# A change to a kernel

A Trainium2 kernel in Tile for eight cores. Each change is traced through the code before it is run; then its result is given, and at the end why.

## The inputs

From the reference program:

~~~python
D_MODEL = 2048
BATCH = 1
SEQ = 256
DEPTH = 1
CHUNK = 64
H_A = 8
DK_A = 128
DV_A = 128
D_A = H_A * DK_A
H_B = 8
DH_B = 128
D_B = H_B * DH_B
N_PAST_CHUNKS = 8
BAND = N_PAST_CHUNKS + 1
REL_FUTURE = CHUNK - 1
REL_PAST = 2 * CHUNK - 1
N_REL = REL_FUTURE + REL_PAST + 1
D_FF = -(-8 * D_MODEL // (3 * 256)) * 256
N_IN = 4 * D_A + 3 * D_B + 2 * D_MODEL
EPS = 1e-6
kernel_name = "hybrid_hgrn2_chunkattn_gated_block"
_drawn_inputs = setup_float32
def setup_float32(seed: int = 0) -> dict:
    key = jax.random.key(0)
    ks = jax.random.split(key, 16)
    f32 = jnp.float32
    def nrm(k, shape, scale):
        return jax.random.normal(k, shape, f32) * scale
    return {
        "x": nrm(ks[0], (BATCH, SEQ, D_MODEL), 1.0),
        "w_in": nrm(ks[1], (DEPTH, D_MODEL, N_IN), D_MODEL ** -0.5),
        "b_gate": nrm(ks[2], (DEPTH, 2 * D_MODEL), 0.02),
        "norm_mix": 1.0 + nrm(ks[3], (DEPTH, D_MODEL), 0.02),
        "norm_ffn": 1.0 + nrm(ks[4], (DEPTH, D_MODEL), 0.02),
        "hgrn_lb_logits": nrm(ks[5], (DEPTH + 1, D_A), 0.5),
        "hgrn_out_gain": 1.0 + nrm(ks[6], (DEPTH, D_A), 0.02),
        "q_gain": 1.0 + nrm(ks[7], (DEPTH, DH_B), 0.02),
        "k_gain": 1.0 + nrm(ks[8], (DEPTH, DH_B), 0.02),
        "rel_bias": nrm(ks[9], (DEPTH, H_B, N_REL), 0.1),
        "w_proj_a": nrm(ks[10], (DEPTH, D_A, D_MODEL), D_A ** -0.5),
        "w_proj_b": nrm(ks[11], (DEPTH, D_B, D_MODEL), D_B ** -0.5),
        "w_out": nrm(ks[12], (DEPTH, D_MODEL, D_MODEL), D_MODEL ** -0.5),
        "w_ffn_in": nrm(ks[13], (DEPTH, D_MODEL, 2 * D_FF), D_MODEL ** -0.5),
        "w_ffn_out": nrm(ks[14], (DEPTH, D_FF, D_MODEL), D_FF ** -0.5),
    }
def setup_float32(seed=0):
    import zlib
    import numpy as np
    out = dict(_drawn_inputs(seed))
    spreads = {}
    factors = {'b_gate': 8.0,
     'norm_mix': 5.508,
     'norm_ffn': 16.623,
     'hgrn_lb_logits': 2.881,
     'hgrn_out_gain': 7.943,
     'q_gain': 8.0,
     'k_gain': 8.0,
     'rel_bias': 24.472}
    for name, (base, spread) in spreads.items():
        noise = np.random.default_rng([zlib.crc32(name.encode()), seed]).standard_normal(out[name].shape)
        drawn = base * np.exp(spread * noise) if base else spread * noise
        out[name] = __import__('jax').numpy.asarray(drawn.astype(out[name].dtype))
    for name, factor in factors.items():
        out[name] = (out[name] * factor).astype(out[name].dtype)
    return out
def setup_inputs():
    return {k: jnp.asarray(v).astype(jnp.bfloat16) for k, v in setup_float32(0).items()}
~~~

## The kernel

This version passes the check below.

~~~python
import numpy as np
import ml_dtypes
from concourse import bass, mybir
ACT = mybir.ActivationFunctionType
OP = mybir.AluOpType
BF = mybir.dt.bfloat16
F32 = mybir.dt.float32
I32 = mybir.dt.int32
AX = mybir.AxisListType
GROUPS = [list(range(8))]
EIGHT = ("core_a", "core_b", "hbm")
EPS = 1e-6
D = 2048
KT = 16
FH = 704
SYNC = mybir.DependencyInfo(mybir.DependencyClass.Sync, mybir.DependencyReason.DATA)
LEVELS = (128, 64, 32, 16, 8, 4, 2, 1)
C_ID, C_J, C_MASK, C_BLK = 0, 128, 256, 448
def input_shard_spec():
    return {
        "norm_ffn": (None, EIGHT),
        "hgrn_lb_logits": (None, EIGHT),
        "hgrn_out_gain": (None, EIGHT),
        "rel_bias": (None, EIGHT, None),
        "w_proj_a": (None, None, EIGHT),
        "w_proj_b": (None, None, EIGHT),
        "w_out": (None, None, EIGHT),
        "w_ffn_out": (None, None, EIGHT),
    }
def _constants():
    c = np.zeros((128, 576), np.float32)
    c[:, C_ID : C_ID + 128] = np.eye(128)
    c[:, C_J : C_J + 128] = np.eye(128)[::-1]
    s = (np.arange(128) % 32)[:, None]
    t = np.arange(32)[None, :]
    for j, b in enumerate((16, 8, 4, 2, 1)):
        ok = (s // (2 * b) == t // (2 * b)) & (s % (2 * b) < b) & (t % (2 * b) >= b)
        c[:, C_MASK + 32 * j : C_MASK + 32 * j + 32] = ok
    c[:, C_MASK + 160 : C_MASK + 192] = s == t
    c[:, C_BLK : C_BLK + 128] = (np.arange(128)[:, None] // 32) == (np.arange(128)[None, :] // 32)
    return c.astype(ml_dtypes.bfloat16)
def kernel(tc, ins, outs):
    nc = tc.nc
    V, S, P, T, Q = nc.vector, nc.scalar, nc.gpsimd, nc.tensor, nc.sync
    out = outs[0]
    consts = nc.inline_tensor(_constants(), name="consts_tab")
    relx = nc.dram_tensor("relx", [384], BF)
    with (
        tc.sbuf_pool(name="sb", bufs=1) as sb,
        tc.psum_pool(name="psA", bufs=4) as psA,
        tc.psum_pool(name="psB", bufs=4) as psB,
        tc.manual_schedule(engines={mybir.EngineType.PE, mybir.EngineType.SP, mybir.EngineType.DVE, mybir.EngineType.Activation, mybir.EngineType.Pool}),
    ):
        def bank(pool=psA):
            return pool.tile([128, 512], F32, name="bank", tag="bank")
        def bankb():
            return bank(psB)
        def tl(shape, dt, name, tag=None):
            return sb.tile(shape, dt, name=name, tag=tag or name)
        cst = tl([128, 576], BF, "cst")
        zid = tl([128, 384], BF, "zid")
        ones = tl([128, 1], BF, "ones")
        ident = cst[:, C_ID : C_ID + 128]
        anti = cst[:, C_J : C_J + 128]
        mask = cst[:, C_MASK : C_MASK + 192]
        blk = cst[:, C_BLK : C_BLK + 128]
        w_fq = tl([128, KT, 256], BF, "w_fq", "s_fq")
        w_qk = tl([128, KT, 256], BF, "w_qk", "s_b")
        w_v = tl([128, 8, 256], BF, "w_v")
        w_ig = tl([128, KT, 256], BF, "w_ig", "s_ig")
        w_g = tl([128, KT, 512], BF, "w_g", "s_g")
        w_pa = tl([128, 8, 256], BF, "w_pa")
        w_pb = tl([128, 8, 256], BF, "w_pb")
        w_o = tl([128, KT, 256], BF, "w_o")
        w_fhi = tl([128, KT, 2, 320], BF, "w_fhi")
        w_half = tl([128, KT, 2, 64], BF, "w_half", "s_half")
        w_flo = tl([128, KT, 2, 384], BF, "w_flo")
        x_own = tl([128, 2, 256], BF, "x_own")
        x_sb = tl([128, 2, D], BF, "x_sb", "s_x")
        hT = tl([128, KT, 256], BF, "hT", "s_h")
        rmix = tl([16, 128], BF, "rmix")
        rows = tl([16, 128], BF, "rows")
        gmix = tl([128, 16], F32, "gmix")
        cols = tl([128, 16], F32, "cols")
        onesf = tl([128, 256], F32, "onesf")
        mhalf = tl([128, 4], F32, "mhalf")
        V.memset(rows[:], 0.0)
        V.memset(mhalf[:], -0.5)
        V.memset(onesf[:], 1.0)
        V.memset(ones[:], 1.0)
        V.memset(zid[:], 0.0)
        def rpow(dst, src):
            P.tensor_tensor(dst, src, mhalf[:, 0 : src.shape[-1]], OP.pow)
        snd = [[tl([128, 8, 128], BF, f"snd{i}{h}") for h in range(2)] for i in range(3)]
        for h in range(2):
            V.memset(snd[0][h][:], 0.0)
        order = []
        depth = [4]
        def load(dst, src, after=None):
            n = depth[0]
            i = Q.dma_start(out=dst, in_=src).ins
            for dep in ([order[-n].name] if len(order) >= n else []) + ([after.name] if after else []):
                tc.add_manual_dep(i, dep, SYNC, reason="load order")
            order.append(i)
            return i
        xv = ins["x"][0].rearrange("(h p) d -> p h d", p=128)
        for c in range(4):
            load(x_sb[:, :, 512 * c : 512 * c + 512], xv[:, :, 512 * c : 512 * c + 512])
            if c == 0:
                Q.dma_start(out=cst[:, 0:128], in_=consts[:, 0:128])
                Q.dma_start(out=rmix[:], in_=ins["norm_mix"][0, :].rearrange("(k p) -> k p", p=128))
        tc.keep_in_program_order(S.preload_act_table_set("natural_log_exp_and_others"))
        P.dma_start(out=rows[6:8], in_=ins["hgrn_lb_logits"][:, :])
        P.dma_start(out=rows[8:9], in_=ins["q_gain"][:, :])
        P.dma_start(out=rows[9:10], in_=ins["k_gain"][:, :])
        P.dma_start(out=rows[0:2], in_=ins["norm_ffn"][0, :].rearrange("(k p) -> k p", p=128))
        pid_q = nc.sync.partition_id()
        pid_p = nc.gpsimd.partition_id()
        pid_s = nc.scalar.partition_id()
        pid_v = nc.vector.partition_id()
        pid_t = nc.tensor.partition_id()
        rel_row = tl([1, 384], BF, "rel_row")
        gain_bc = tl([128, 128], BF, "gain_bc")
        for j in range(2):
            P.dma_start(
                out=rows[2 + 2 * j : 4 + 2 * j],
                in_=ins["b_gate"][0, bass.ds(pid_p * 256 + D * j, 256)].rearrange("(k p) -> k p", p=128),
            )
        P.dma_start(out=rel_row[:, 64:255], in_=ins["rel_bias"][0, :, :])
        P.dma_start(out=cst[:, 128:576], in_=consts[:, 128:576])
        P.dma_start(out=gain_bc[:], in_=ins["hgrn_out_gain"][0, :].partition_broadcast(128))
        wi = ins["w_in"][0].rearrange("(k p) n -> p k n", p=128)
        def load_pair(dst, ks, col, after=None):
            for k in ks:
                load(dst[:, k : k + 4], wi[:, k : k + 4, bass.ds(pid_q * 256 + col, 256)], after)
                after = None
        def load_gates(j, ks, after=None):
            for k in ks:
                load(
                    w_g[:, k : k + 4, 256 * j : 256 * j + 256],
                    wi[:, k : k + 4, bass.ds(pid_q * 256 + 7168 + D * j, 256)],
                    after,
                )
                after = None
        K4 = range(0, KT, 4)
        load_pair(w_fq, K4, 0)
        load_pair(w_qk, K4, 4096)
        load_pair(w_ig, K4[:2], 2048)
        for h in range(2):
            P.memset(snd[1][h][:], 0.0)
        def load_proj():
            for w, nm in ((w_pb, "w_proj_b"), (w_pa, "w_proj_a")):
                for k in range(0, 8, 4):
                    load(w[:, k : k + 4], ins[nm][0].rearrange("(k p) n -> p k n", p=128)[:, k : k + 4])
        def load_out(ks, after=None):
            for k in ks:
                load(w_o[:, k : k + 4], ins["w_out"][0].rearrange("(k p) n -> p k n", p=128)[:, k : k + 4], after)
                after = None
        wf = ins["w_ffn_in"][0].rearrange("(r e p) n -> p e r n", e=2, p=128)
        def load_ffn(hi, ks, after):
            t, c0, w = (w_fhi, 384, 320) if hi else (w_flo, 0, 384)
            n = ks.step
            for k in ks:
                for u in range(2):
                    load(t[:, k : k + n, u], wf[:, k // 8, k % 8 : k % 8 + n, bass.ds(pid_q * FH + 5632 * u + c0, w)], after)
                    after = None
        def warm(n):
            p = bank()
            for _ in range(n):
                T.matmul(p[:, 0:384], zid[:, 0:128], zid[:], start=True, stop=True)
        warm(3)
        pc = bankb()
        T.matmul(pc[:, 0:16], rmix[:], ident[0:16, 0:16], start=True, stop=True)
        V.tensor_copy(gmix[:], pc[:, 0:16])
        ss8 = tl([128, 2, 5], F32, "ss8")
        V.memset(ss8[:, :, 4:5], EPS)
        ss = tl([128, 2], F32, "ss")
        rstd = tl([128, 2], F32, "rstd")
        junk = tl([128, D], BF, "junk", "s_E")
        diag = tl([128, 256], F32, "diag")
        R = tl([128, 256], F32, "R")
        hbg = tl([128, 4], F32, "hbg")
        lb = tl([128, 8], F32, "lb")
        qk = tl([128, 1], F32, "qk")
        G = tl([128, 256], BF, "G")
        c1, lc2 = lb[:, 1:2], lb[:, 3:4]
        pqk = [bank() for _ in range(2)]
        def project_qk(ks):
            for k in ks:
                for h in range(2):
                    T.matmul(pqk[h][:, 0:256], hT[:, k, 128 * h : 128 * h + 128], w_qk[:, k], start=k == 0, stop=k == KT - 1)
        for c in range(4):
            for h in range(2):
                S.activation(junk[:, 512 * c : 512 * c + 512], x_sb[:, h, 512 * c : 512 * c + 512], ACT.Square, scale=D**-0.5, accum_out=ss8[:, h, c : c + 1])
        def transpose(c):
            if c == 3:
                V.reduce_sum(ss[:], ss8[:], axis=AX.X)
                rpow(rstd[:], ss[:])
            for h in range(2):
                pt = bankb()
                for j in range(4):
                    k = 4 * c + j
                    T.matmul(pt[:, 128 * j : 128 * j + 128], x_sb[:, h, 128 * k : 128 * k + 128], ident, start=True, stop=True)
                hs = slice(128 * h, 128 * h + 128)
                V.tensor_tensor(
                    hT[:, 4 * c : 4 * c + 4, hs],
                    pt[:].rearrange("p (k t) -> p k t", k=4),
                    gmix[:, 4 * c : 4 * c + 4].unsqueeze(2).to_broadcast([128, 4, 128]),
                    OP.mult,
                )
        def project_f(ks):
            for k in ks:
                for a in range(2):
                    T.matmul(pf[a][:, 0:256], w_fq[:, k, 128 * a : 128 * a + 128], hT[:, k], start=k == 0, stop=k == KT - 1)
        pf = [bank() for _ in range(2)]
        transpose(0)
        warm(2)
        transpose(1)
        warm(2)
        project_f(range(0, 4))
        transpose(2)
        project_f(range(4, 8))
        transpose(3)
        project_f(range(8, 12))
        T.matmul(pc[:, 16:32], rows[:], ident[0:16, 0:16], start=True, stop=True)
        project_f(range(12, KT))
        for h in range(2):
            V.tensor_scalar(diag[:, 128 * h : 128 * h + 128], ident, rstd[:, h : h + 1], None, OP.mult)
        P.tensor_copy(x_own[:], x_sb[:, :, bass.ds(pid_p * 256, 256)])
        for h in range(2):
            P.memset(snd[2][h][:], 0.0)
        trow = tl([1, 128], BF, "trow")
        srow = tl([1, 128], BF, "srow")
        def misc():
            V.tensor_copy(zid[:, 128:256], ident)
            V.memset(trow[:], 0.0)
            V.memset(srow[:], 0.0)
            V.memset(trow[:, 0:64], 1.0)
            V.memset(srow[:, 64:128], -1e30)
            V.tensor_copy(rel_row[:, 0:64], rel_row[:, 64:65].to_broadcast([1, 64]))
            V.tensor_copy(rel_row[:, 255:384], rel_row[:, 254:255].to_broadcast([1, 129]))
            P.dma_start(out=relx[:].rearrange("(o n) -> o n", o=1), in_=rel_row[:])
        def tables():
            V.tensor_copy(cols[:], pc[:, 16:32])
            V.tensor_tensor(lb[:, 0:1], cols[:, 7:8], cols[:, 6:7], OP.subtract)
            S.activation(lb[:, 0:1], lb[:, 0:1], ACT.Exp)
            V.tensor_tensor(qk[:], cols[:, 8:9], cols[:, 9:10], OP.mult)
            V.tensor_scalar(hbg[:], cols[:, 2:6], 0.5, None, OP.mult)
            V.tensor_scalar(lb[:, 0:1], lb[:, 0:1], 1.0, None, OP.add)
            V.tensor_scalar(qk[:], qk[:], 128.0**0.5, None, OP.mult)
            V.reciprocal(lb[:, 1:2], lb[:, 0:1])
            V.tensor_scalar(lb[:, 2:3], lb[:, 1:2], -1.0, 1.0, OP.mult, OP.add)
            V.tensor_scalar(lb[:, 2:3], lb[:, 2:3], 1e-30, None, OP.max)
        def scale_rows():
            pR = bankb()
            for h in range(2):
                w = slice(128 * h, 128 * h + 128)
                T.matmul(pR[:, w], onesf[:, 0:128], diag[:, w], start=True, stop=True)
            S.copy(R[:], pR[:, 0:256])
        x_in = tl([128, 2, 256], F32, "x_in")
        e_in = tl([128, 2, 256], F32, "e_in")
        l_in = tl([128, 2, 256], F32, "l_in")
        lf = tl([128, 256], F32, "lf")
        b = tl([128, 256], F32, "b")
        k_ = tl([128, 256], BF, "k_")
        q_ = tl([128, 256], BF, "q_")
        d = tl([128, 8, 256], F32, "d", "s_x")
        E_ = tl([128, 8, 256], BF, "E", "s_E")
        qke = tl([128, 16, 256], BF, "qke", "s_qk")
        qe, ke = qke[:, 0:8], qke[:, 8:16]
        natB = tl([128, 2, 256], BF, "natB")
        natI = tl([128, 2, 256], BF, "natI")
        natV = tl([128, 256], BF, "natV")
        def sides(ap, B):
            v = ap.rearrange("p (n w) -> p n w", w=2 * B)
            return v[:, :, 0:B], v[:, :, B : 2 * B]
        def level_diff(ls, p1, p2):
            for l in ls:
                B = LEVELS[l]
                bl, br = sides(b[:], B)
                dl, dr = sides(d[:, l], B)
                mid = bl[:, :, B - 1 : B].to_broadcast([128, 128 // B, B])
                (P if B in p1 else V).tensor_tensor(dl, mid, bl, OP.subtract)
                (P if B in p2 else V).tensor_tensor(dr, br, mid, OP.subtract)
        def level_mult(dst, src, l0, l1):
            n = l1 - l0
            V.tensor_tensor(dst[:, l0:l1], E_[:, l0:l1], src[:].unsqueeze(1).to_broadcast([128, n, 256]), OP.mult)
        def project(w):
            p = [bank() for _ in range(2)]
            n = w.shape[-1]
            for k in range(KT):
                for h in range(2):
                    T.matmul(p[h][:, 0:n], hT[:, k, 128 * h : 128 * h + 128], w[:, k], start=k == 0, stop=k == KT - 1)
                if k % 4 == 3 and k < KT - 1:
                    yield
            result["nat"] = p
        def sender(i, z, eng_pid, shift=0):
            return rcv[i][:].rearrange("p h (z s) f -> p h z s f", z=2)[:, :, z, bass.ds((eng_pid // 2 + 4 - shift) % 4, 1)]
        def half_major(ap):
            return ap.rearrange("p (h o f) -> p h o f", h=2, o=1)
        def hgrn_in(z):
            V.tensor_tensor(half_major(x_in[:, z]), sender(0, 1 - z, pid_v), half_major(R[:]), OP.mult)
            S.activation(e_in[:, z], x_in[:, z], ACT.Exp, scale=-1.0)
        def hgrn_f():
            V.tensor_scalar(e_in[:, 0], e_in[:, 0], 1e30, None, OP.min)
            S.activation(l_in[:, 0], e_in[:, 0], ACT.Ln, bias=onesf[:, 0:1])
            S.activation(lf[:], e_in[:, 0], ACT.Ln, bias=onesf[:, 0:1], scale=c1)
            V.tensor_scalar(e_in[:, 1], e_in[:, 1], 1e30, None, OP.min)
            V.tensor_tensor(lf[:], lf[:], l_in[:, 0], OP.subtract)
            V.tensor_tensor_scan(b[:], onesf[:], lf[:], 0.0, OP.mult, OP.add)
            V.tensor_tensor(e_in[:, 0], x_in[:, 0], l_in[:, 0], OP.add)
        def hgrn_kq():
            S.activation(k_[:], e_in[:, 0], ACT.Exp, scale=-1.0, bias=lc2)
            S.activation(l_in[:, 1], e_in[:, 1], ACT.Ln, bias=onesf[:, 0:1])
            S.activation(l_in[:, 1], l_in[:, 1], ACT.Exp, scale=-1.0)
            V.tensor_tensor(q_[:], x_in[:, 1], l_in[:, 1], OP.mult)
        def hgrn_exp(l0, l1):
            S.activation(E_[:, l0:l1], d[:, l0:l1], ACT.Exp)
        def side_mult(dst, src, s):
            for l, B in enumerate(LEVELS[:3]):
                V.tensor_tensor(sides(dst[:, l], B)[s], sides(E_[:, l], B)[s], sides(src[:], B)[s], OP.mult)
        anchors = {}
        kk = tl([128, 2, 128], F32, "kk")
        ksq = tl([128, 128], F32, "ksq")
        result = {}
        def attention():
            s4 = tl([128, 4], F32, "s4")
            r4 = tl([128, 4], F32, "r4")
            for h in range(2):
                S.activation(ksq[:], natB[:, 1, 128 * h : 128 * h + 128], ACT.Square, accum_out=s4[:, 2 + h : 3 + h])
            nb = natB[:, 0].rearrange("p (h c) -> p h c", h=2)
            V.tensor_tensor(kk[:], nb, nb, OP.mult)
            V.reduce_sum(s4[:, 0:2], kk[:], axis=AX.X)
            V.tensor_scalar(s4[:], s4[:], 128 * EPS, None, OP.add)
            yield
            S.activation(r4[:], s4[:], ACT.Ln)
            S.activation(r4[:], r4[:], ACT.Exp, scale=-0.5)
            yield
            qn = tl([128, 4, 128], BF, "qn")
            pt = bankb()
            for c in (2, 3, 0, 1):
                V.tensor_scalar(qn[:, c], natB[:, c // 2, 128 * (c % 2) : 128 * (c % 2) + 128], r4[:, c : c + 1], None, OP.mult)
            for c in (2, 3, 0, 1):
                T.matmul(pt[:, 128 * c : 128 * c + 128], qn[:, c], ident, start=True, stop=True)
            yield
            qT = tl([128, 256], BF, "qT")
            kT = tl([128, 256], BF, "kT")
            S.copy(kT[:], pt[:, 256:512])
            S.activation(qT[:], pt[:, 0:256], ACT.Copy, scale=qk[:])
            yield
            sc = bankb()
            for h, j in ((0, 0), (1, 0), (1, 1)):
                o = sc[:, 128 * (h + j) : 128 * (h + j) + 128]
                T.matmul(o, G[:, 0:128] if j == h else G[:, 128:256], anti, start=True, stop=False)
                if j == h:
                    T.matmul(o, trow[:], srow[:], start=False, stop=False)
                T.matmul(o, qT[:, 128 * h : 128 * h + 128], kT[:, 128 * j : 128 * j + 128], start=False, stop=True)
            yield
            mx = tl([128, 2], F32, "mx")
            sm = tl([128, 2], F32, "sm")
            pr = [tl([128, 128 + 128 * h], BF, f"pr{h}") for h in range(2)]
            ws = [slice(0, 128), slice(128, 384)]
            for h in range(2):
                V.reduce_max(mx[:, h : h + 1], sc[:, ws[h]], axis=AX.X)
            V.tensor_scalar(mx[:], mx[:], -1.0, None, OP.mult)
            for h in range(2):
                S.activation(pr[h][:], sc[:, ws[h]], ACT.Exp, bias=mx[:, h : h + 1], accum_out=sm[:, h : h + 1])
            yield
            V.reciprocal(sm[:], sm[:])
            for h in range(2):
                V.tensor_scalar(pr[h][:], pr[h][:], sm[:, h : h + 1], None, OP.mult)
            pp = bankb()
            for c in range(3):
                T.matmul(pp[:, 128 * c : 128 * c + 128], pr[0][:] if c == 0 else pr[1][:, 128 * c - 128 : 128 * c], ident, start=True, stop=True)
            pT = tl([128, 384], BF, "pT")
            S.copy(pT[:], pp[:, 0:384])
            yield
            po = bankb()
            T.matmul(po[:, 0:128], natV[:, 0:128], pT[:, 0:128], start=True, stop=True)
            T.matmul(po[:, 128:256], natV[:, 0:128], pT[:, 128:256], start=True, stop=False)
            T.matmul(po[:, 128:256], natV[:, 128:256], pT[:, 256:384], start=False, stop=True)
            for h in range(2):
                ys = tl([128, 128], BF, f"ysB{h}")
                anchors["yb"] = S.activation(ys[:], po[:, 128 * h : 128 * h + 128], ACT.Copy, scale=0.5).ins
                gather(yB[:, :, 128 * h : 128 * h + 128], ys[:])
        sc_a = bankb()
        V.memset(sc_a[:, 0:256], 0.0)
        def hgrn_scores():
            sc = sc_a
            sd = bankb()
            T.matmul(sc[:, 256:384], ke[:, 0, 0:128], qe[:, 0, 128:256], start=True, stop=True)
            for h in range(2):
                t0 = 128 * h
                T.matmul(sc[0:64, t0 + 64 : t0 + 128], ke[:, 1, t0 : t0 + 64], qe[:, 1, t0 + 64 : t0 + 128], start=True, stop=True)
                for m in range(2):
                    s0 = t0 + 64 * m
                    T.matmul(sc[64 * m : 64 * m + 32, s0 + 32 : s0 + 64], ke[:, 2, s0 : s0 + 32], qe[:, 2, s0 + 32 : s0 + 64], start=True, stop=True)
            for h in range(2):
                for m in range(4):
                    w = slice(128 * h + 32 * m, 128 * h + 32 * m + 32)
                    for j in range(6):
                        kk = ke[:, 3 + j, w] if j < 5 else k_[:, w]
                        qq = qe[:, 3 + j, w] if j < 5 else q_[:, w]
                        c = 192 * h + 32 * j
                        T.matmul(sd[32 * m : 32 * m + 32, c : c + 32], kk, qq, start=True, stop=True)
            xT = tl([128, 128], BF, "xT")
            S.copy(xT[:], sc[:, 256:384])
            yield
            mk = tl([128, 2, 6, 32], F32, "mk")
            V.tensor_tensor(
                mk[:],
                sd[:, 0:384].rearrange("p (h j t) -> p h j t", h=2, j=6),
                mask.rearrange("p (j t) -> p j t", j=6).unsqueeze(1).to_broadcast([128, 2, 6, 32]),
                OP.mult,
            )
            red = tl([128, 2, 32], F32, "red")
            V.reduce_sum(red[:], mk[:].rearrange("p h j t -> p h t j"), axis=AX.X)
            yield
            ex = tl([128, 2, 4, 32], F32, "ex")
            for h in range(2):
                V.tensor_tensor(ex[:, h], red[:, h].unsqueeze(1).to_broadcast([128, 4, 32]), blk.rearrange("p (m t) -> p m t", m=4), OP.mult)
            sT = tl([128, 2, 128], BF, "sT")
            V.tensor_tensor(sT[:], ex[:].rearrange("p h m t -> p h (m t)"), sc[:, 0:256].rearrange("p (h t) -> p h t", h=2), OP.add)
            result["xT"], result["sT"] = xT, sT
        def hgrn_out():
            xT, sT = result["xT"], result["sT"]
            po = po_a
            T.matmul(po[:, 0:128], sT[:, 0], natI[:, 0, 0:128], start=True, stop=True)
            T.matmul(po[:, 256:384], xT[:], natI[:, 0, 0:128], start=True, stop=False)
            T.matmul(po[:, 256:384], sT[:, 1], natI[:, 0, 128:256], start=False, stop=True)
            so = tl([128, 4], F32, "so")
            jk = tl([128, 129], BF, "jk2")
            ya = tl([128, 2, 128], BF, "ya")
            for h in range(2):
                S.activation(jk[:], po[:, 256 * h : 256 * h + 129], ACT.Square, scale=128**-0.5, accum_out=so[:, h : h + 1])
            rpow(so[:, 2:4], so[:, 0:2])
            yield
            py = bankb()
            for h in range(2):
                V.scalar_tensor_tensor(ya[:, h], po[:, 256 * h : 256 * h + 128], so[:, 2 + h : 3 + h], gg[:, h], OP.mult, OP.mult)
                T.matmul(py[:, 128 * h : 128 * h + 128], ya[:, h], ident, start=True, stop=True)
            for h in range(2):
                ys = tl([128, 128], BF, f"ysA{h}")
                anchors["ya"] = S.activation(ys[:], py[:, 128 * h : 128 * h + 128], ACT.Copy, scale=0.25).ins
                gather(yA[:, :, 128 * h : 128 * h + 128], ys[:])
        gg = tl([128, 2, 128], F32, "gg")
        def gate_t():
            S.activation(gg[:], natI[:, 1].rearrange("p (h c) -> p h c", h=2), ACT.Tanh, scale=0.5)
        def gate_a():
            gv = natI[:, 1].rearrange("p (h c) -> p h c", h=2)
            V.scalar_tensor_tensor(gg[:], gg[:], 1.0, gv, OP.add, OP.mult)
            V.tensor_tensor(gg[:], gg[:], gain_bc[:].unsqueeze(1).to_broadcast([128, 2, 128]), OP.mult)
        eg = tl([128, 4, 256], F32, "eg")
        pgs = {}
        def gate_mm(c, part):
            if part == 0:
                pgs[c] = bank()
            for k in range(8 * part, 8 * part + 8):
                T.matmul(pgs[c][:, 0:256], w_g[:, k, 128 * c : 128 * c + 128], hT[:, k], start=k == 0, stop=k == KT - 1)
        def gate_ev(c):
            xg = tl([128, 256], F32, f"xg{c}", ("x_in", "e_in")[c % 2])
            V.tensor_tensor(xg[:], pgs[c][:, 0:256], R[:], OP.mult)
            S.activation(eg[:, c], xg[:], ACT.Tanh, bias=hbg[:, c : c + 1], scale=0.5)
        def run(gen, n):
            for _ in range(n):
                next(gen, None)
        rcv = [tl([128, 2, 8, 128], BF, f"rcv{i}", t) for i, t in enumerate(("s_yB", "s_half", "s_y"))]
        pig = project(w_ig)
        att, scores = attention(), hgrn_scores()
        with tc.collective(replica_groups=GROUPS, shared_outs=[t[:, h] for t in rcv for h in range(2)], sems=6) as cc0:
            sems0 = list(cc0.sems)
            def put(i, h, p, shift=0):
                S.activation(
                    snd[i][h][:, bass.ds((pid_s + shift) % 4 * 2, 2)],
                    p[h][:, 0:256].rearrange("p (a c) -> p a c", a=2),
                    ACT.Copy,
                    scale=rstd[:, h : h + 1],
                )
            def swap(i, h):
                sem = sems0.pop(0)
                inc = cc0.remote_dma_broadcast_einops(rcv[i][:, h], snd[i][h][:], remote_sem=sem, rearrange="R p S f -> S p R f")
                cc0.wait_inc(sem, inc, acquire=[rcv[i][:, h]])
            def unpack(i, dst):
                for z in range(2):
                    V.tensor_copy(half_major(dst[:, z]), sender(i, z, pid_v))
            tables()
            for a in range(2):
                S.activation(snd[0][0][:, bass.ds(pid_s % 4 * 2 + a, 1)], pf[a][:, 0:128].unsqueeze(1), ACT.Copy)
            for a in (1, 0):
                anchors["s0"] = V.tensor_copy(snd[0][1][:, bass.ds(pid_v % 4 * 2 + a, 1)], pf[a][:, 128:256].unsqueeze(1)).ins
            for h in range(2):
                swap(0, h)
            load_pair(w_ig, K4[2:], 2048, anchors["s0"])
            for k in (0, 4):
                load(
                    w_v[:, k : k + 4],
                    wi[:, bass.ds(pid_q // 4 * 8 + k, 4), bass.ds((pid_q + 1) % 4 * 256 + 6144, 256)],
                )
            scale_rows()
            project_qk(range(0, KT))
            misc()
            hgrn_in(0)
            hgrn_in(1)
            for h in range(2):
                put(1, h, pqk)
                swap(1, h)
            S.activation(lb[:, 3:4], lb[:, 2:3], ACT.Ln)
            load_gates(0, K4)
            load_gates(1, K4[:2])
            P.dma_start(out=G[:], in_=bass.AP(relx, 0, [[1, 128], [1, 256]]))
            hgrn_f()
            level_diff(range(0, 3), (32,), (32,))
            hgrn_kq()
            run(pig, 4)
            hgrn_exp(0, 3)
            level_diff(range(3, 8), (16, 4), (8, 2))
            hgrn_exp(3, 6)
            for h in range(2):
                put(2, h, result["nat"])
            hgrn_exp(6, 8)
            unpack(1, natB)
            run(att, 1)
            side_mult(ke, k_, 0)
            side_mult(qe, q_, 1)
            run(att, 1)
            pv = [bank() for _ in range(2)]
            for k in range(8):
                for h in range(2):
                    T.matmul(
                        pv[h][:, 0:256],
                        hT[:, bass.ds(pid_t // 4 * 8 + k, 1), 128 * h : 128 * h + 128].rearrange("p o t -> p (o t)"),
                        w_v[:, k],
                        start=k == 0,
                        stop=k == 7,
                    )
            for h in range(2):
                put(2, h, pv, 1)
                swap(2, h)
            S.preload_act_table_set("exp_and_others")
            load_gates(1, K4[2:])
            load_proj()
            load_out(K4[:2])
            level_mult(ke, k_, 3, 6)
            level_mult(qe, q_, 3, 6)
            gate_mm(0, 0)
            run(att, 1)
            level_mult(ke, k_, 6, 8)
            level_mult(qe, q_, 6, 8)
            run(att, 1)
            gate_mm(0, 1)
            run(scores, 1)
            run(att, 1)
            run(scores, 1)
            run(att, 1)
            gate_mm(1, 0)
            run(scores, 1)
            unpack(2, natI)
            gate_t()
            V.tensor_tensor(half_major(natV[:]), sender(2, 0, pid_v, 1), sender(2, 1, pid_v, 1), OP.add)
            gate_a()
        po_a = bankb()
        for h in range(2):
            V.memset(po_a[:, 256 * h + 128 : 256 * h + 129], (EPS * 128) ** 0.5)
        yA = tl([128, 8, 256], BF, "yA", "s_y")
        yB = tl([128, 8, 256], BF, "yB", "s_yB")
        mAll = [tl([128, 2, 8, 128], BF, f"mAll{h}", ("s_E", "s_x")[h]) for h in range(2)]
        gAll = tl([128, 2, 8, 256], BF, "gAll", "s_qk")
        sAll = tl([8, 256], F32, "sAll")
        x1b = [tl([128, 2, 128], BF, f"x1b{h}") for h in range(2)]
        def proj(h, c):
            w = slice(128 * h, 128 * h + 128)
            pm = bank()
            for i, wt, y in ((0, w_pa, yA), (1, w_pb, yB)):
                o = pm[:, 128 * i : 128 * i + 128]
                for k in range(8):
                    T.matmul(o, wt[:, k, 128 * c : 128 * c + 128], y[:, k, w], start=k == 0, stop=k == 7)
            m2 = tl([128, 2, 128], F32, f"m2{c}")
            V.scalar_tensor_tensor(m2[:], eg[:, c::2, w], 1.0, pm[:, 0:256].rearrange("p (i t) -> p i t", i=2), OP.add, OP.mult)
            ms = tl([128, 128], BF, f"ms{h}{c}")
            anchors[f"m{h}{c}"] = V.tensor_tensor(ms[:], m2[:, 0], m2[:, 1], OP.add).ins
            return ms
        w2lo = tl([128, 8, 3, 256], BF, "w2lo", "s_b")
        w2hi = tl([128, 8, 2, 256], BF, "w2hi", "s_fq")
        w2h = tl([128, 4, 256], BF, "w2h", "s_ig")
        shared = [sAll[:]] + [y[:, :, 128 * h : 128 * h + 128] for y in (yA, yB) for h in range(2)]
        shared += [m[:, c] for m in mAll for c in range(2)]
        shared += [gAll[:, c, :, 128 * h : 128 * h + 128] for h in range(2) for c in range(2)]
        with tc.collective(replica_groups=GROUPS, shared_outs=shared, sems=13) as cc:
            sems = list(cc.sems)
            def gather(dst, src, pat="R p f -> S p R f"):
                sem = sems.pop(0)
                inc = cc.remote_dma_broadcast_einops(dst, src, remote_sem=sem, repeat=pat)
                cc.wait_inc(sem, inc, acquire=[dst])
            PAT3 = "R p c f -> S p R c f"
            out_a = hgrn_out()
            run(out_a, 1)
            gate_mm(1, 1)
            run(att, 1)
            run(out_a, 1)
            gate_mm(2, 0)
            run(att, 1)
            load_out(K4[2:], anchors["yb"])
            gate_ev(0)
            gate_ev(1)
            gate_mm(2, 1)
            gate_ev(2)
            gate_mm(3, 0)
            gate_mm(3, 1)
            gate_ev(3)
            for h in range(2):
                for c in range(2):
                    gather(mAll[h][:, c], proj(h, c)[:])
                    u = 2 * h + c
                    load(
                        w_fhi[:, u // 2 * 2 : u // 2 * 2 + 2, u % 2],
                        wf[:, 0, u // 2 * 2 : u // 2 * 2 + 2, bass.ds(pid_q * FH + 5632 * (u % 2) + 384, 320)],
                        anchors[f"m{h}{c}"],
                    )
            def wout(h):
                gx = tl([128, 2, 128], BF, f"gx{h}")
                px = [bank() for _ in range(2)]
                def part(e, c):
                    o = px[e][:, 0:128]
                    if c == 0:
                        T.matmul(o, x_own[:, h, 128 * e : 128 * e + 128], ident, start=True, stop=False)
                    for r in range(8):
                        i = T.matmul(o, w_o[:, 2 * r + c, 128 * e : 128 * e + 128], mAll[h][:, c, r], start=False, stop=c * r == 7)
                        if r == 0:
                            anchors[f"o{h}{e}{c}"] = i.ins
                part(0, 0)
                if h == 0:
                    part(1, 0)
                part(0, 1)
                for e in range(2):
                    if e == 1:
                        if h == 1:
                            part(1, 0)
                        part(1, 1)
                    o = px[e][:, 0:128]
                    anchors[f"g{h}"] = V.tensor_scalar(gx[:, e], o, cols[:, e : e + 1], None, OP.mult).ins
                    gather(gAll[:, e, :, 128 * h : 128 * h + 128], gx[:, e])
                return px
            def norm_out(h, px):
                sq = tl([128, 2, 128], BF, f"sq{h}")
                for e in range(2):
                    S.activation(sq[:, e], px[e][:, 0:128], ACT.Square)
                    V.tensor_copy(x1b[h][:, e], px[e][:, 0:128])
                for e in range(2):
                    T.matmul(pq[0:1, 128 * h : 128 * h + 128], ones[:, 0:1], sq[:, e], start=e == 0, stop=e == 1)
            pxs = [wout(h) for h in range(2)]
            pq = bankb()
            for h in range(2):
                norm_out(h, pxs[h])
            sr = tl([1, 256], F32, "sr")
            S.copy(sr[:], pq[0:1, 0:256])
            gather(sAll[:], sr[:], "R p f -> S (R p) f")
            load_ffn(True, K4[1:], anchors["g1"])
            load_ffn(False, K4, None)
            w2d = ins["w_ffn_out"][0].rearrange("(r f) n -> r f n", r=8)
            for f in range(2):
                for q in range(0, 8, 4):
                    load(w2hi[:, q : q + 4, f], w2d[q : q + 4, 384 + 128 * f : 512 + 128 * f].rearrange("r p n -> p r n"))
            for q in range(2):
                load(w2h[64 * q : 64 * q + 64], w2d.rearrange("(a z) f n -> z f a n", z=2)[q, 640:704])
            for f in range(3):
                for q in range(0, 8, 4):
                    load(w2lo[:, q : q + 4, f], w2d[q : q + 4, 128 * f : 128 + 128 * f].rearrange("r p n -> p r n"))
        aHi = tl([128, 8, 2, 256], BF, "aHi", "s_h")
        aLo = tl([128, 8, 3, 256], BF, "aLo", "s_g")
        aH = tl([128, 8, 256], BF, "aH", "s_y")
        fAll = [tl([128, 8, 256], BF, f"fAll{i}", t) for i, t in enumerate(("s_x", "s_yB"))]
        shared2 = [aH[0:64], aHi[:], aLo[:, :, 0:2], aLo[:, :, 2], fAll[0][:], fAll[1][:, :, 0:128], fAll[1][:, :, 128:256]]
        with tc.collective(replica_groups=GROUPS, shared_outs=shared2, sems=7) as cc:
            sems = list(cc.sems)
            rb = tl([128, 256], F32, "rb", "kk")
            s2 = tl([128, 4], F32, "s2")
            diag2 = tl([128, 256], F32, "diag2", "diag")
            def scale_a():
                pq = bankb()
                for h in range(2):
                    T.matmul(pq[:, h : h + 1], sAll[:, 128 * h : 128 * h + 128], onesf[0:8, 0:1], start=True, stop=True)
                V.tensor_scalar(s2[:, 0:2], pq[:, 0:2], 1.0 / D, EPS, OP.mult, OP.add)
                rpow(s2[:, 2:4], s2[:, 0:2])
                for h in range(2):
                    V.tensor_scalar(diag2[:, 128 * h : 128 * h + 128], ident, s2[:, 2 + h : 3 + h], None, OP.mult)
            def scale_b():
                pb = bankb()
                T.matmul(pb[:, 0:256], onesf[:, 0:128], diag2[:], start=True, stop=True)
                S.copy(rb[:], pb[:, 0:256])
            def ffn_hi():
                pg = [[bank(), bank()], [bank(), bank()], [bankb(), None]]
                for k in range(0, KT, 2):
                    S.copy(w_half[:, k : k + 2], w_fhi[:, k : k + 2, :, 256:320])
                for k in range(KT):
                    if k == 6:
                        scale_a()
                    if k == 13:
                        scale_b()
                    for j in range(3):
                        for u in range(2):
                            if j < 2:
                                w = w_fhi[:, k, u, 128 * j : 128 * j + 128]
                            elif u == 0:
                                w = w_half[:, k].rearrange("p u c -> p (u c)")
                            else:
                                continue
                            T.matmul(pg[j][u][:, 0:256], w, gAll[:, k // 8, k % 8], start=k == 0, stop=k == KT - 1)
                return pg
            def ffn_lo(j):
                pgu = [bankb(), bankb()] if j % 2 == 0 else [bank(), bank()]
                for u in range(2):
                    for k in range(KT):
                        T.matmul(pgu[u][:, 0:256], w_flo[:, k, u, 128 * j : 128 * j + 128], gAll[:, k // 8, k % 8], start=k == 0, stop=k == KT - 1)
                return pgu
            def glu(dst, gv, uv, n):
                z = tl([128, 256], F32, "z", "lf")
                V.tensor_tensor(z[0:n], gv, rb[0:n], OP.mult)
                ez = tl([128, 256], F32, "ez", "b")
                S.activation(ez[0:n], z[0:n], ACT.Tanh, scale=0.5)
                zu = tl([128, 256], F32, "zu", "l_in")
                V.scalar_tensor_tensor(zu[0:n], uv, 0.5, rb[0:n], OP.mult, OP.mult)
                V.tensor_tensor(zu[0:n], zu[0:n], z[0:n], OP.mult)
                V.scalar_tensor_tensor(dst, ez[0:n], 1.0, zu[0:n], OP.add, OP.mult)
            pg = ffn_hi()
            tH = pg[2][0]
            u5 = tl([64, 256], F32, "u5")
            S.copy(u5[:], tH[64:128, 0:256])
            actH = tl([64, 256], BF, "actH")
            glu(actH[:], tH[0:64, 0:256], u5[:], 64)
            gather(aH[0:64], actH[:])
            actHi = tl([128, 2, 256], BF, "actHi", "natB")
            actLo = tl([128, 3, 256], BF, "actLo", "mk")
            lo = [ffn_lo(0)]
            for j in range(2):
                glu(actHi[:, j], pg[j][0][:, 0:256], pg[j][1][:, 0:256], 128)
            gather(aHi[:], actHi[:], PAT3)
            for j in range(3):
                if j < 2:
                    lo.append(ffn_lo(j + 1))
                glu(actLo[:, j], lo[j][0][:, 0:256], lo[j][1][:, 0:256], 128)
                if j == 0:
                    V.tensor_copy(aH[64:128, 0:8:2], aH[0:64, 1:8:2])
                if j == 1:
                    gather(aLo[:, :, 0:2], actLo[:, 0:2], PAT3)
            gather(aLo[:, :, 2], actLo[:, 2])
            outs_ = ((0, 0, 256), (1, 0, 128), (1, 128, 128))
            pos = []
            for h, c0, n in outs_:
                po = bank()
                pos.append(po)
                cs = slice(c0, c0 + n)
                ts = slice(128 * h, 128 * h + 128)
                for e in range(2):
                    z0 = 128 - 128 * e + c0
                    T.matmul(po[:, 0:n], x1b[h][:, e], zid[:, z0 : z0 + n], start=e == 0, stop=False)
                for a in range(4):
                    T.matmul(po[:, 0:n], aH[:, 2 * a, ts], w2h[:, a, cs], start=False, stop=False)
                for i in range(2):
                    for r in range(8):
                        T.matmul(po[:, 0:n], aHi[:, r, i, ts], w2hi[:, r, i, cs], start=False, stop=False)
            for q, (h, c0, n) in enumerate(outs_):
                po = pos[q]
                cs = slice(c0, c0 + n)
                ts = slice(128 * h, 128 * h + 128)
                for j in range(3):
                    for r in range(8):
                        T.matmul(po[:, 0:n], aLo[:, r, j, ts], w2lo[:, r, j, cs], start=False, stop=j * r == 14)
                f = tl([128, n], BF, f"f{q}")
                S.copy(f[:], po[:, 0:n])
                gather(fAll[h][:, :, cs], f[:])
                if c0 + n == 256:
                    Q.dma_start(out=out[0, ts, :], in_=fAll[h][:].rearrange("p r c -> p (r c)"))
~~~

## The check

Each version is built for the chip and then run in the instruction-level simulator with its race detector on. The run must end, and the outputs must be finite and agree with the reference within bounds. A version can fail by a data race, a semaphore race, a deadlock, NaN or inf, wrong values, a read of memory that it has not written, or a refusal by the build. The simulator fills memory that was never written with NaN and refuses most reads of bytes that still belong to an earlier tile. Tile gives a tile its slot at its first write; tiles of one tag take their slots in the order in which the code first writes them, while other ready work may be reordered; a deadlock over slots is found when the kernel is built. The race detector takes semaphore waits and drains, with what follows from them, as order. Queue order serves between TensorE's matmuls and transposes, except in the row-tile case below; on another engine it does not order a compute instruction's write after an earlier compute instruction's read, whatever the distance. It also counts as data races, when nothing orders them, two engines on one PSUM bank and 32-partition quadrant, reads included; two matmuls from different row tiles of one tiling mode into one bank and quadrant; and two Pool instructions in which different Q7 cores both read or both write the same 16 partitions, the cores being counted from each operand's start partition. A wait on an engine's compute instruction covers its earlier compute instructions. Most reads of SBUF or PSUM bytes last written under another tensor's name are refused, padding included.

## Change 1, to the kernel above

~~~diff
--- before.py
+++ after.py
@@ -94,7 +94,7 @@
         snd = [[tl([128, 8, 128], BF, f"snd{i}{h}") for h in range(2)] for i in range(3)]
         for h in range(2):
             V.memset(snd[0][h][:], 0.0)
-        order = []
+        order, anchors, result = [], {}, {}
         depth = [4]
         def load(dst, src, after=None):
             n = depth[0]
@@ -145,7 +145,6 @@
         K4 = range(0, KT, 4)
         load_pair(w_fq, K4, 0)
         load_pair(w_qk, K4, 4096)
-        load_pair(w_ig, K4[:2], 2048)
         for h in range(2):
             P.memset(snd[1][h][:], 0.0)
         def load_proj():
@@ -192,6 +191,12 @@
         for c in range(4):
             for h in range(2):
                 S.activation(junk[:, 512 * c : 512 * c + 512], x_sb[:, h, 512 * c : 512 * c + 512], ACT.Square, scale=D**-0.5, accum_out=ss8[:, h, c : c + 1])
+        def scale_rows():
+            pR = bankb()
+            for h in range(2):
+                w = slice(128 * h, 128 * h + 128)
+                T.matmul(pR[:, w], onesf[:, 0:128], diag[:, w], start=True, stop=True)
+            result["pR"] = pR
         def transpose(c):
             if c == 3:
                 V.reduce_sum(ss[:], ss8[:], axis=AX.X)
@@ -202,6 +207,10 @@
                     k = 4 * c + j
                     T.matmul(pt[:, 128 * j : 128 * j + 128], x_sb[:, h, 128 * k : 128 * k + 128], ident, start=True, stop=True)
                 hs = slice(128 * h, 128 * h + 128)
+                if c >= 2 and h == 1:
+                    for j in range(4):
+                        S.activation(hT[:, 4 * c + j, hs], pt[:, 128 * j : 128 * j + 128], ACT.Copy, scale=gmix[:, 4 * c + j : 4 * c + j + 1])
+                    continue
                 V.tensor_tensor(
                     hT[:, 4 * c : 4 * c + 4, hs],
                     pt[:].rearrange("p (k t) -> p k t", k=4),
@@ -219,13 +228,14 @@
         warm(2)
         project_f(range(0, 4))
         transpose(2)
+        transpose(3)
         project_f(range(4, 8))
-        transpose(3)
+        T.matmul(pc[:, 16:32], rows[:], ident[0:16, 0:16], start=True, stop=True)
         project_f(range(8, 12))
-        T.matmul(pc[:, 16:32], rows[:], ident[0:16, 0:16], start=True, stop=True)
-        project_f(range(12, KT))
         for h in range(2):
             V.tensor_scalar(diag[:, 128 * h : 128 * h + 128], ident, rstd[:, h : h + 1], None, OP.mult)
+        scale_rows()
+        project_f(range(12, KT))
         P.tensor_copy(x_own[:], x_sb[:, :, bass.ds(pid_p * 256, 256)])
         for h in range(2):
             P.memset(snd[2][h][:], 0.0)
@@ -251,12 +261,6 @@
             V.reciprocal(lb[:, 1:2], lb[:, 0:1])
             V.tensor_scalar(lb[:, 2:3], lb[:, 1:2], -1.0, 1.0, OP.mult, OP.add)
             V.tensor_scalar(lb[:, 2:3], lb[:, 2:3], 1e-30, None, OP.max)
-        def scale_rows():
-            pR = bankb()
-            for h in range(2):
-                w = slice(128 * h, 128 * h + 128)
-                T.matmul(pR[:, w], onesf[:, 0:128], diag[:, w], start=True, stop=True)
-            S.copy(R[:], pR[:, 0:256])
         x_in = tl([128, 2, 256], F32, "x_in")
         e_in = tl([128, 2, 256], F32, "e_in")
         l_in = tl([128, 2, 256], F32, "l_in")
@@ -301,28 +305,13 @@
         def hgrn_in(z):
             V.tensor_tensor(half_major(x_in[:, z]), sender(0, 1 - z, pid_v), half_major(R[:]), OP.mult)
             S.activation(e_in[:, z], x_in[:, z], ACT.Exp, scale=-1.0)
-        def hgrn_f():
-            V.tensor_scalar(e_in[:, 0], e_in[:, 0], 1e30, None, OP.min)
-            S.activation(l_in[:, 0], e_in[:, 0], ACT.Ln, bias=onesf[:, 0:1])
-            S.activation(lf[:], e_in[:, 0], ACT.Ln, bias=onesf[:, 0:1], scale=c1)
-            V.tensor_scalar(e_in[:, 1], e_in[:, 1], 1e30, None, OP.min)
-            V.tensor_tensor(lf[:], lf[:], l_in[:, 0], OP.subtract)
-            V.tensor_tensor_scan(b[:], onesf[:], lf[:], 0.0, OP.mult, OP.add)
-            V.tensor_tensor(e_in[:, 0], x_in[:, 0], l_in[:, 0], OP.add)
-        def hgrn_kq():
-            S.activation(k_[:], e_in[:, 0], ACT.Exp, scale=-1.0, bias=lc2)
-            S.activation(l_in[:, 1], e_in[:, 1], ACT.Ln, bias=onesf[:, 0:1])
-            S.activation(l_in[:, 1], l_in[:, 1], ACT.Exp, scale=-1.0)
-            V.tensor_tensor(q_[:], x_in[:, 1], l_in[:, 1], OP.mult)
         def hgrn_exp(l0, l1):
             S.activation(E_[:, l0:l1], d[:, l0:l1], ACT.Exp)
         def side_mult(dst, src, s):
             for l, B in enumerate(LEVELS[:3]):
                 V.tensor_tensor(sides(dst[:, l], B)[s], sides(E_[:, l], B)[s], sides(src[:], B)[s], OP.mult)
-        anchors = {}
         kk = tl([128, 2, 128], F32, "kk")
         ksq = tl([128, 128], F32, "ksq")
-        result = {}
         def attention():
             s4 = tl([128, 4], F32, "s4")
             r4 = tl([128, 4], F32, "r4")
@@ -331,8 +320,8 @@
             nb = natB[:, 0].rearrange("p (h c) -> p h c", h=2)
             V.tensor_tensor(kk[:], nb, nb, OP.mult)
             V.reduce_sum(s4[:, 0:2], kk[:], axis=AX.X)
+            yield
             V.tensor_scalar(s4[:], s4[:], 128 * EPS, None, OP.add)
-            yield
             S.activation(r4[:], s4[:], ACT.Ln)
             S.activation(r4[:], r4[:], ACT.Exp, scale=-0.5)
             yield
@@ -469,6 +458,14 @@
         att, scores = attention(), hgrn_scores()
         with tc.collective(replica_groups=GROUPS, shared_outs=[t[:, h] for t in rcv for h in range(2)], sems=6) as cc0:
             sems0 = list(cc0.sems)
+            def put_v(i, h, p):
+                V.tensor_scalar(
+                    snd[i][h][:, bass.ds(pid_v % 4 * 2, 2)],
+                    p[h][:, 0:256].rearrange("p (a c) -> p a c", a=2),
+                    rstd[:, h : h + 1],
+                    None,
+                    OP.mult,
+                )
             def put(i, h, p, shift=0):
                 S.activation(
                     snd[i][h][:, bass.ds((pid_s + shift) % 4 * 2, 2)],
@@ -483,6 +480,7 @@
             def unpack(i, dst):
                 for z in range(2):
                     V.tensor_copy(half_major(dst[:, z]), sender(i, z, pid_v))
+            S.copy(R[:], result["pR"][:, 0:256])
             tables()
             for a in range(2):
                 S.activation(snd[0][0][:, bass.ds(pid_s % 4 * 2 + a, 1)], pf[a][:, 0:128].unsqueeze(1), ACT.Copy)
@@ -490,39 +488,46 @@
                 anchors["s0"] = V.tensor_copy(snd[0][1][:, bass.ds(pid_v % 4 * 2 + a, 1)], pf[a][:, 128:256].unsqueeze(1)).ins
             for h in range(2):
                 swap(0, h)
-            load_pair(w_ig, K4[2:], 2048, anchors["s0"])
+            load_pair(w_ig, K4, 2048, anchors["s0"])
             for k in (0, 4):
                 load(
                     w_v[:, k : k + 4],
                     wi[:, bass.ds(pid_q // 4 * 8 + k, 4), bass.ds((pid_q + 1) % 4 * 256 + 6144, 256)],
                 )
-            scale_rows()
             project_qk(range(0, KT))
             misc()
             hgrn_in(0)
             hgrn_in(1)
-            for h in range(2):
-                put(1, h, pqk)
+            V.tensor_scalar(e_in[:, 0], e_in[:, 0], 1e30, None, OP.min)
+            S.activation(l_in[:, 0], e_in[:, 0], ACT.Ln, bias=onesf[:, 0:1])
+            S.activation(lf[:], e_in[:, 0], ACT.Ln, bias=onesf[:, 0:1], scale=c1)
+            V.tensor_scalar(e_in[:, 1], e_in[:, 1], 1e30, None, OP.min)
+            put_v(1, 0, pqk)
+            put(1, 1, pqk)
+            for h in range(2):
                 swap(1, h)
-            S.activation(lb[:, 3:4], lb[:, 2:3], ACT.Ln)
+            V.tensor_tensor(e_in[:, 0], x_in[:, 0], l_in[:, 0], OP.add)
+            V.tensor_tensor(lf[:], lf[:], l_in[:, 0], OP.subtract)
+            V.tensor_tensor_scan(b[:], onesf[:], lf[:], 0.0, OP.mult, OP.add)
+            S.activation(k_[:], e_in[:, 0], ACT.Exp, scale=-1.0, bias=lc2)
+            S.activation(l_in[:, 1], e_in[:, 1], ACT.Ln, bias=onesf[:, 0:1])
+            S.activation(l_in[:, 1], l_in[:, 1], ACT.Exp, scale=-1.0)
             load_gates(0, K4)
             load_gates(1, K4[:2])
-            P.dma_start(out=G[:], in_=bass.AP(relx, 0, [[1, 128], [1, 256]]))
-            hgrn_f()
             level_diff(range(0, 3), (32,), (32,))
-            hgrn_kq()
-            run(pig, 4)
+            V.tensor_tensor(q_[:], x_in[:, 1], l_in[:, 1], OP.mult)
             hgrn_exp(0, 3)
             level_diff(range(3, 8), (16, 4), (8, 2))
+            P.dma_start(out=G[:], in_=bass.AP(relx, 0, [[1, 128], [1, 256]]))
+            run(pig, 4)
+            for h in range(2):
+                put(2, h, result["nat"])
             hgrn_exp(3, 6)
-            for h in range(2):
-                put(2, h, result["nat"])
             hgrn_exp(6, 8)
             unpack(1, natB)
             run(att, 1)
             side_mult(ke, k_, 0)
             side_mult(qe, q_, 1)
-            run(att, 1)
             pv = [bank() for _ in range(2)]
             for k in range(8):
                 for h in range(2):
@@ -533,9 +538,11 @@
                         start=k == 0,
                         stop=k == 7,
                     )
-            for h in range(2):
-                put(2, h, pv, 1)
-                swap(2, h)
+            put(2, 0, pv, 1)
+            swap(2, 0)
+            run(att, 1)
+            put(2, 1, pv, 1)
+            swap(2, 1)
             S.preload_act_table_set("exp_and_others")
             load_gates(1, K4[2:])
             load_proj()
@@ -547,20 +554,20 @@
             level_mult(ke, k_, 6, 8)
             level_mult(qe, q_, 6, 8)
             run(att, 1)
+            run(scores, 1)
             gate_mm(0, 1)
-            run(scores, 1)
             run(att, 1)
             run(scores, 1)
-            run(att, 1)
             gate_mm(1, 0)
-            run(scores, 1)
             unpack(2, natI)
             gate_t()
             V.tensor_tensor(half_major(natV[:]), sender(2, 0, pid_v, 1), sender(2, 1, pid_v, 1), OP.add)
+            run(scores, 1)
+            run(att, 1)
+            po_a = bankb()
+            for h in range(2):
+                V.memset(po_a[:, 256 * h + 128 : 256 * h + 129], (EPS * 128) ** 0.5)
             gate_a()
-        po_a = bankb()
-        for h in range(2):
-            V.memset(po_a[:, 256 * h + 128 : 256 * h + 129], (EPS * 128) ** 0.5)
         yA = tl([128, 8, 256], BF, "yA", "s_y")
         yB = tl([128, 8, 256], BF, "yB", "s_yB")
         mAll = [tl([128, 2, 8, 128], BF, f"mAll{h}", ("s_E", "s_x")[h]) for h in range(2)]
~~~

### Trace

1. The diff in order.
 - `order, anchors, result = [], {}, {}`: the two dicts are created earlier and the later copies are dropped.
 - `load_pair(w_ig, K4[:2], 2048)` goes; all four `w_ig` loads come later, behind `anchors["s0"]`.
 - `scale_rows` moves up. It fills a psB bank, kept as `result["pR"]`; the copy into `R` moves into `cc0`.
 - `transpose(c)` for c of 2 and 3, h=1: four ScalarE copies with `scale=gmix[...]` write `hT`.
 - `transpose(3)`, the `rows` matmul, `diag` and `scale_rows()` move before parts of `project_f`.
 - `hgrn_f` and `hgrn_kq` are removed and written inline in another order.
 - `attention`: the first `yield` moves above the add of `128 * EPS`.
 - `put_v` is new and serves `snd[1][0]` from `pqk[0]`.
 - The line `S.activation(lb[:, 3:4], lb[:, 2:3], ACT.Ln)` is removed.
 - The G load, `put(2, ...)`, the `att` and `scores` steps, and `po_a` with its memsets move.

2. Names. `load` reads only `order` and `after.name`. `anchors["s0"]` is set in `cc0` before `load_pair(w_ig, K4, 2048, anchors["s0"])`. `result["pR"]` is set by `scale_rows()` before `S.copy(R[:], result["pR"][:, 0:256])`, and `result["nat"]` at the end of `run(pig, 4)`. The generator yields at k = 3, 7 and 11, so the fourth `next` runs to the end and sets it. All names exist when used.

3. New ScalarE evacuation. Is every `hT` block still written? For c=2, h=1, j runs 0..3, k is 8..11 and the destination is `hT[:, 8+j, 128:256]`; the source is `pt[:, 128j:128j+128]`, with `gmix[:, 8+j : 9+j]`, a [128,1] F32 column, as scale. c=3 covers 12..15. The PSUM read by ScalarE is legal, and h=0 and h=1 use different banks, so VectorE and ScalarE do not meet on one. The blocks are complete.

4. Can the earlier `transpose(3)` lock the slots? psB has four: `pc` is live until `cols` is copied, leaving three for the `pt` tiles. `pt(3,0)` needs an older `pt` freed by VectorE, or by ScalarE for h=1. ScalarE does its eight Square calls first, which need only `x_sb`. VectorE's `reduce_sum(ss...)` waits for those Squares, then goes on to h=0 of c=3. No engine waits on a later instruction of its own queue, so no cycle forms.

5. `pR` and `sc_a`. First writes run `pt(3,1)`, `pR`, `sc_a`. With `pc`, `pR` and `sc_a` held, one slot remains, and the next psB write is attention's `pt`. Before that, `S.copy(R...)` frees `pR` and `tables()` frees `pc`. PE reaches the `pR` matmuls after `project_f(8..11)`; they need `diag`, which needs `rstd` from GpSimd's pow. GpSimd's queue before that holds DMAs and memsets with no dependence on PE. This closes.

6. Later psB use. The `att` steps are counted: step 1 after `unpack(1)`, 2 between the two `put(2, ., pv, 1)`, 3 and 4 around the level multiplies, 5 after `gate_mm(0, 1)`, 6 before `po_a`, then 7 and 8 in the second collective. That makes eight segments for seven yields, as the function holds. `scores` has three segments and three runs. At step 5 the live banks are `sc_a`, `sd` and `sc`. When `po_a` is memset, `sc_a` has been read by `sT` and `sc` by the exponentials. The four slots suffice.

7. psA. First writes run the warm banks, `pf` (2), `pqk` (2), nat (2), `pv` (2), `pgs`. nat needs `pf` released by the `snd[0]` copies; `pv` needs `pqk` released by `put_v` and `put(1, 1, pqk)`; both are issued earlier. `put_v` writes columns `pid_v % 4 * 2` and the next of `snd[1][0]`, the block that `put` would choose, times `rstd[:, 0:1]`. Equivalent.

8. The inlined gate chain, line by line. `e_in[:, 0]` is clamped, `l_in[:, 0]` takes its Ln, and `lf` reads it with `scale=c1`. Then VectorE overwrites `e_in[:, 0]` with `x_in + l_in`, a write after ScalarE's read; it is a tile, so the tracked dependency orders it. `lf` subtract and the scan into `b` follow, before `level_diff`. `q_` is formed after both passes on `l_in[:, 1]`. The ordering is sound.

9. The constants of that chain: who writes `c1` and `lc2`? `c1, lc2 = lb[:, 1:2], lb[:, 3:4]`. `tables()` writes `lb[:, 0:1]` (subtract, Exp, add 1), `lb[:, 1:2]` (reciprocal) and `lb[:, 2:3]` (affine, then max with 1e-30). Column 3 is not among them. In the passing code it came from `S.activation(lb[:, 3:4], lb[:, 2:3], ACT.Ln)` after `swap(1, h)`. The diff removes that line, and no added line in any hunk writes `lb[:, 3:4]`: `tables` is only context, and the inlined block writes `e_in`, `l_in`, `lf`, `b`, `k_` and `q_`.

10. Is column 3 read? The added line is `S.activation(k_[:], e_in[:, 0], ACT.Exp, scale=-1.0, bias=lc2)`. The Trainium skill's ScalarE page gives `out = func(scale * in + bias)`, so the [128,1] pointer operand enters every element. `lb` is a [128, 8] F32 tile under its own tag with no memset, so bytes 12..15 of each partition's row are unwritten under that name. No schedule can fill them. Because columns 0..2 are written, the tile has a slot and an owner, and nothing shown would refuse it at build.

11. Remaining places. The G load moves later on GpSimd, after the relx store, and before `att` step 5 reads G; its reach is 127 + 255 = 382, under 384. The `w_ig` loads precede `run(pig, 4)`. The memsets of `po_a` at columns 128 and 384 precede the Square reads of 129 columns. None adds a fault.

12. Weighing. The one certain fault is the read of the unwritten `lb[:, 3:4]` by the `k_` activation. Its NaN fill would spread through `k_` into the scores if the read were let through, so NaN is the close alternative; the cause and the first event are the unwritten read. The forecast is a failure there.

Verdict before the run: it reads memory that it has not written, or goes out of bounds (chance of passing: 3 in 100).

### Result

The version read memory that it had not written, or went out of bounds.

~~~text
concourse.bass_interp.WorkerFailure: Worker process crashed during simulation: 1 (exit code 1), 2 (exit code 1), 3 (exit code 1), 4 (exit code 1), 6 (exit code 1), 7 (exit code 1), 8 (exit code 1)
Worker 1 raised RuntimeError: Attempt to read data for sbuf tensor lb_194 (id: 44) accessed memory that's uninitialized
(The other workers' errors are in this exception's `raised`, and on stderr.)
~~~

## Trying a fix

Steps 9 and 10 found this fault. The message's `lb_194` is the tile `lb`, read uninitialized on worker 1, as `bias=lc2`, column 3, by the `k_` activation. The repair restores the removed Ln ahead of that read, after `tables()` has filled column 2.

~~~diff
--- before.py
+++ after.py
@@ -510,4 +510,5 @@
             V.tensor_tensor(lf[:], lf[:], l_in[:, 0], OP.subtract)
             V.tensor_tensor_scan(b[:], onesf[:], lf[:], 0.0, OP.mult, OP.add)
+            S.activation(lb[:, 3:4], lb[:, 2:3], ACT.Ln)
             S.activation(k_[:], e_in[:, 0], ACT.Exp, scale=-1.0, bias=lc2)
             S.activation(l_in[:, 1], e_in[:, 1], ACT.Ln, bias=onesf[:, 0:1])
~~~

The Ln writes column 3 on all 128 partitions from the clamped column 2, and Tile orders the following read after it. It needs no new tile or bank and runs before `exp_and_others` is preloaded. ScalarE waits only for VectorE work already issued in `tables()`. The remaining risk is a fault hidden by the early stop, in the moved bank uses or the collective sends; the four psB slots and the generator counts recount correctly. Chance of passing: 87 in 100.

The patched version passed the check.

The run confirms that the one added Ln closes the unwritten read and that no second fault stood behind it in the simulator; the patched version was not run on a chip. The patch cures the fault: `lc2` holds its intended value again. It gives up only the removal of that line, and the rest of change 1 stays. Any place on ScalarE after `tables()` and ahead of the `k_` activation would also serve.

## Why change 1 failed

The deciding rule comes from the check: most reads of memory that was never written are refused, and that of the bias operand `lc2` is one of them. It holds on every schedule here, because no instruction left in the program writes the column that `lc2` names. Before the change, the Ln that stood after `swap(1, h)` and ahead of `hgrn_kq()` protected the read.

A chip would be harmed too: by the formula that step 10 takes from the Trainium skill's ScalarE page, stale bytes would enter every element of `k_` (not run).

The trace in hindsight. The forecast was right, by the real cause, which steps 9 and 10 hold. Step 2 is false in "`load` reads only `order` and `after.name`": it also reads `depth[0]`, which is still defined, so nothing follows from it. The other counts hold on recounting: eight `att` segments for seven yields, three `scores` segments for two yields, and a reach of 382 in `relx`. The result settles the doubt in step 12: the read was refused before any NaN could spread. The patched version, with the rest of the change intact, passed, so the closures on slots held when the kernel was built, and those on order held in the simulator.

To carry over. When helper functions are inlined and reordered, list each column of a small shared table that the moved lines read, aliases such as `lc2` included, and find a remaining line that writes it before the first read.
